# A change to a kernel

A Trainium2 kernel in raw Bass. Each change is traced through the code before it is run; then its result is given, and at the end why.

## The inputs

From the reference program:

~~~python
D_MODEL = 1024
BATCH = 1
SEQ = 512
DEPTH = 1
GRID_W = 64
CTX_LEN = 256
N_HEADS = 8
N_KV_HEADS = 2
HEAD_DIM = 64
GQA_GROUP = N_HEADS // N_KV_HEADS
ATT_WIDTH = N_HEADS * HEAD_DIM
KV_WIDTH = N_KV_HEADS * HEAD_DIM
CONV_WIDTH = D_MODEL - ATT_WIDTH
CONV_GROUPS = 8
CONV_K = 3
WINDOW = 128
BLOCK = 128
ROPE_THETA = 10000.0
N_EXPERTS = 16
EC_CAPACITY_FACTOR = 2
D_EXPERT = 1024
EPS = 1e-6
IN_WIDTH = ATT_WIDTH + 2 * KV_WIDTH + 3 * CONV_WIDTH
SPLIT_POINTS = [ATT_WIDTH, ATT_WIDTH + KV_WIDTH, ATT_WIDTH + 2 * KV_WIDTH,
                ATT_WIDTH + 2 * KV_WIDTH + CONV_WIDTH, ATT_WIDTH + 2 * KV_WIDTH + 2 * CONV_WIDTH]
DEPTH_2 = 2
N_MIXERS = 2
N_POOL_LAYERS = (DEPTH_2 + 1) // 2
N_MLA_LAYERS = DEPTH_2 // 2
POOL_WINDOWS = (2, 4, 8, 16)
N_POOL_GROUPS = len(POOL_WINDOWS)
POOL_GROUP = D_MODEL // N_POOL_GROUPS
N_HEADS_2 = D_MODEL // 128
QK_NOPE = 128
QK_ROPE = 64
QK_HEAD = QK_NOPE + QK_ROPE
V_HEAD = 128
Q_LORA = 3 * D_MODEL // 4
Q_BLOCK = 128
def setup_inputs(seed=0):
    out = dict(first_inputs(seed))
    for name, value in second_inputs(seed + 1).items():
        if name != "x":
            out[name + "_2"] = value
    return out
def setup_inputs(seed=0):
    import zlib
    import numpy as np
    out = dict(_drawn_inputs(seed))
    spreads = {}
    factors = {'ctx': 3.254,
     'b_ada': 4.1,
     'sink': 8.0,
     'g_ffn': 2.806,
     'mla_q_norm_2': 8.0,
     'mla_kv_norm_2': 7.184,
     'mla_q_head_norm_2': 8.0,
     'mla_k_head_norm_2': 8.0}
    for name, (base, spread) in spreads.items():
        noise = np.random.default_rng([zlib.crc32(name.encode()), seed]).standard_normal(out[name].shape)
        drawn = base * np.exp(spread * noise) if base else spread * noise
        out[name] = __import__('jax').numpy.asarray(drawn.astype(out[name].dtype))
    for name, factor in factors.items():
        out[name] = (out[name] * factor).astype(out[name].dtype)
    return out
~~~

## The kernel

This version passes the check below. Parts that the changes do not touch are left out, as marked.

~~~python
from contextlib import ExitStack
import numpy as np
import concourse.bass as bass
from concourse import mybir
F32 = mybir.dt.float32
F32R = mybir.dt.float32r
I32 = mybir.dt.int32
ALU = mybir.AluOpType
ACT = mybir.ActivationFunctionType
AX_X = mybir.AxisListType.X
P = 128
T = 512
C = 256
D = 1024
KD = D // P
H, HD = 8, 64
NB = T // P
E, SLOTS = 16, 64
PAIRS = E // 2
F2 = 2816
KF = F2 // P
# ... lines 22 to 26 left out
STAGE = 4
WIDE = HALF_KF * P
RING = 12
# ... lines 30 to 33 left out
COL, NCOLS = {}, 0
for _n, _k in _names:
    COL[_n] = (NCOLS, _k)
# ... lines 37 to 46 left out
def window_means():
    i, j = np.arange(P)[:, None], np.arange(P)[None, :]
    first, rest, before, low = [], [], [], []
    for w in WINDOWS:
        inside = (i <= j) & (j < i + w)
        count = np.minimum(np.arange(P) + 1, w).astype(np.float32)
        whole = (inside / count - (i == j)).astype(np.float32)
        high = (whole.view(np.int32) & np.int32(-4096)).view(np.float32)
# ... lines 55 to 95 left out
def build(nc, A, out):
    st = ExitStack()
    with st:
        def sem(name):
            return st.enter_context(nc.semaphore(name))
        base = 16512
        def place(name, shape, dt, at):
            return nc.alloc_sbuf_tensor_at(name, shape, dt, offset=base + at)
        def up(n):
            return (n + 31) // 32 * 32
        KB = 1024
        TILE = T * 4
        X0, HH, HL, G = 0, 16 * KB, 32 * KB, 48 * KB
        ST = G + KF * 2 * TILE
        WH = ST + STAGE * WIDE * 4
        WL = WH + 2 * WIDE * 4
        TM = WL + 2 * WIDE * 4
        CO = TM + 11 * TILE
        x = place("x", [P, KD, T], F32, X0)
        hH = place("hH", [P, KD, T], F32R, HH)
        hL = place("hL", [P, KD, T], F32R, HL)
        stage = place("stage", [P, STAGE, WIDE], F32, ST)
        wH = place("wH", [P, 2, WIDE], F32R, WH)
        wL = place("wL", [P, 2, WIDE], F32R, WL)
        std = place("std", [P, T], F32, TM)
        rstd = place("rstd", [P, T], F32, TM + TILE)
        ssq = place("ssq", [P, T], F32, TM + 2 * TILE)
        sq = place("sq", [P, 2, T], F32, TM + 3 * TILE)
        hraw = place("hraw", [P, 2, T], F32, TM + 5 * TILE)
        sg = place("sg", [P, 2, T], F32, TM + 7 * TILE)
        gf = place("gf", [P, 2, T], F32, TM + 9 * TILE)
        cols = place("cols", [P, NCOLS], F32, CO)
        tabs = place("tabs", [P, NTAB], F32, CO + up(NCOLS * 4))
        c2 = CO + up(NCOLS * 4) + up(NTAB * 4)
        ones = place("ones", [P, P], F32, c2)
        eps = place("eps", [P, 1], F32, c2 + 512)
        mod = place("mod", [P, 64], F32, c2 + 544)
        gain1 = place("gain1", [P, 3 * KD], F32, c2 + 544 + 256)
        stat = place("stat", [P, 64], F32, c2 + 544 + 256 + 96)
# ... lines 135 to 149 left out
        window = place("window", [P, 3 * P], F32, G + 85 * KB)
        catH, catL = hH, hL
        ring = place("ring", [P, 2 * RING, 1024], F32, G + 24 * KB)
        h2 = place("h2", [P, KD, T], F32, HH)
        h2t = place("h2t", [P, NB, D], F32, HL)
        pos = place("pos", [E, T], F32, G)
        afT = place("afT", [E, T], F32, G + 2 * KB)
        work = place("work", [E, 2, T], F32, G + 4 * KB)
        xs = place("xs", [P, D], F32, G)
# ... lines 159 to 164 stand in the diff
        pickgT = place("pickgT", [P, T], F32, TM + 9 * TILE)
        af = place("af", [P, NB, E], F32, TM + 4 * TILE)
        posT = place("posT", [P, NB, E], F32, TM + 4 * TILE + 256)
        top = place("top", [E, 8, 8], F32, TM + 4 * TILE + 512)
        wr = place("wr", [P, KD, E], F32, TM + 7 * TILE)
        gH = place("gH", [P, KF, T], F32R, G)
        gL = place("gL", [P, KF, T], F32R, G + KF * TILE)
        tokH = place("tokH", [P, NB, D], F32R, G)
# ... lines 173 to 198 left out
        pb = [st.enter_context(nc.psum_tensor(f"pb{i}", [P, 512], F32)) for i in range(8)]
        def col(name, k=0):
            return cols[:, COL[name][0] + k:COL[name][0] + k + 1]
        def tab(name, n=None):
            a, k = TAB[name]
            return tabs[:, a:a + (n or k)]
# ... lines 205 to 210 left out
        mod_summed, mod_ready, gain_ready = sem("mod_summed"), sem("mod_ready"), sem("gain_ready")
        strip_landed = [sem(f"strip_landed{i}") for i in range(STAGE)]
        strip_hi, strip_lo, strip_used = sem("strip_hi"), sem("strip_lo"), sem("strip_used")
        out_taken = sem("out_taken")
        sq_done, ssq_done, norm_summed = sem("sq_done"), sem("ssq_done"), sem("norm_summed")
        std_done, rstd_done = sem("std_done"), sem("rstd_done")
        x_normed, rstd_both = sem("x_normed"), sem("rstd_both")
        h_raw, h_hi, h_lo = sem("h_raw"), sem("h_hi"), sem("h_lo")
# ... lines 219 to 231 left out
        exp_landed = [sem(f"exp_landed{i}") for i in range(RING)]
        exp_used = sem("exp_used")
        pick_ready, pickg_ready, pg_turned, pgT_ready = sem("pick_ready"), sem("pickg_ready"), sem("pg_turned"), sem("pgT_ready")
        gathered, xs_act, xs_dve, xs_turned = sem("gathered"), sem("xs_act"), sem("xs_dve"), sem("xs_turned")
# ... lines 236 to 241 stand in the diff
        hq_sq, hq_summed, hq_std, hq_rstd, hq_out = sem("hq_sq"), sem("hq_summed"), sem("hq_std"), sem("hq_rstd"), sem("hq_out")
        kr_cleared, gained, select_loaded, spread = sem("kr_cleared"), sem("gained"), sem("select_loaded"), sem("spread")
        out_stored = sem("out_stored")
        W_IN, W_OUT, FFN1A = 0, 18, 26
        NFFN = 2 * KF + 2 * KD
        POOL = FFN1A + NFFN
# ... lines 248 to 256 left out
        width = [KD * P] * FFN1A
# ... lines 258 to 261 left out
        T_OUT, T_FFN1A = 18, 26
        T_POOL = T_FFN1A + KF + KD
        T_FFN2A = T_POOL + KD
        T_FFN1B = T_FFN2A + KF + KD
        T_MIN = T_FFN1B + KF + KD
        T_MQ = T_MIN + 9
        T_MK = T_MQ + 12
        T_MV = T_MK + 8
        T_MOUT = T_MV + 8
        T_FFN2B = T_MOUT + KD
# ... lines 272 to 277 stand in the diff
        FOLDED = [q in (NFIN, N1A, NMA, N2A, N1B, NMB, NQL, N2B) for q in range(12)]
        RAW0 = [sum(k for r, k in enumerate(KT[:q]) if not FOLDED[r]) for q in range(12)]
        HI0 = [sum(k for r, k in enumerate(KT[:q]) if r != N1A) for q in range(12)]
        LO0 = [sum(k for r, k in enumerate(KT[:q]) if IS_SPLIT[r]) for q in range(12)]
        SCALE1 = float(HD) ** -0.5
        SCALE2 = float(NOPE + ROPE) ** -0.5
        UNITS = [(n, a, j) for n in range(NB) for a in range(4) for j in range(2)]
        def keys(n):
            return max(0, n - 1) * P, min(NB, n + 2) * P
        def block_at(u):
            return u // 8 if 0 <= u < len(UNITS) and u % 8 == 7 else None
        GAIN = {N1A: "ffn1a", NMA: "mixa", N2A: "ffn2a", N1B: "ffn1b", NMB: "mixb", N2B: "ffn2b"}
# ... lines 290 to 295 stand in the diff
            return 2 * (tile % 2)
        def shifted(n, it, by=4):
            return n if it is None else it * by + n
# ... lines 299 to 302 left out
        ROT_AT = {1: 0, 3: 1, 4: 2, 5: 3, 6: 4}
        def b_units(u):
            return min(max(u - 8, 0), 16)
# ... lines 306 to 313 stand in the diff
        @block.sync
        def _(sp):
            sp.dma_start(cols[:, :], A["cols"]).then_inc(cols_loaded, 16)
            def ada(a):
                if 4 <= a < 20:
                    sp.wait_ge(ada_used, a - 3)
                elif a >= 20:
                    sp.wait_ge(ada_added, a - 19)
# ... lines 322 to 324 left out
            def strip(n, src, it=None):
                if n >= STAGE:
                    sp.wait_ge(strip_lo, shifted(n - STAGE + 1, it))
                sp.dma_start(stage[:, n % STAGE, 0:width[n]], src).then_inc(strip_landed[n % STAGE], 16)
# ... lines 329 to 359 left out
            for n in range(8):
                strip(W_OUT + n, A["w_out"][n])
                if n == 3:
                    sp.wait_ge(rope_done, 5)
                    sp.wait_ge(cat_lo, 4)
                    sp.dma_start(wr[:, :, :], A["w_router"].rearrange("p (k e) -> p k e", k=KD)).then_inc(wr_loaded, 16)
            def experts(d, it):
                w = 2 * (d % RING)
                sp.dma_start(ring[:, w:w + 2, :], A["experts"][it, d].rearrange("p (e f) -> p e f", e=2)).then_inc(exp_landed[d % RING], 16)
            sp.wait_ge(pv_done, NB)
            sp.wait_ge(pt_act, 32)
            sp.wait_ge(att_lo, NB)
            sp.wait_ge(cat_lo, 4)
            for d in range(8):
                experts(d, 0)
            sp.wait_ge(strip_lo, FFN1A)
            sp.wait_ge(strip_used, FFN1A)
            for d in range(8, RING):
                experts(d, 0)
            with sp.Fori(0, PAIRS - 1) as i:
# ... lines 380 to 389 stand in the diff
                strip(POOL + n, A["pool_w"][POOL_STRIP[n]])
            sp.wait_ge(strip_used, POOL)
            sp.dma_start(band_raw[:, :], A["tabs"][:, NTAB:NTAB + NBAND]).then_inc(band_loaded, 16)
            ffn(FFN2A, 1)
            ffn(FFN1B, 2)
            for n in range(9):
                strip(M_IN + n, A["mla_in"][n])
            sp.wait_ge(strip_used, M_IN)
            sp.dma_start(posi[:, :], A["positions"]).then_inc(pos_loaded, 16)
            sp.dma_start(select[:, :, :], A["select"].rearrange("h (k p) -> h k p", p=P)).then_inc(select_loaded, 16)
# ... lines 400 to 403 left out
            sp.wait_ge(h_lo, LO0[N2B])
            sp.dma_start(cmask[:, :], A["causal"]).then_inc(mask_loaded, 16)
            for n in range(8):
                strip(M_OUT + n, A["mla_out"][n])
            ffn(FFN2B, 3)
            for m in range(KD):
                sp.wait_ge(out_taken, T_FFN2B + KF + m + 1)
                sp.dma_start(out[:, m * T:(m + 1) * T], x[:, m, :]).then_inc(out_stored, 16)
            sp.wait_ge(out_stored, 16 * KD)
        @block.gpsimd
# ... lines 414 to 426 stand in the diff
            pool.wait_ge(sq_done, SQ0[N2B])
            pool.memset(kr[:, :, :], 0.0).then_inc(kr_cleared, 1)
        @block.scalar
        def _(act):
            def hi(n, it=None):
                if n >= N_STRIPS:
# ... lines 433 to 441 stand in the diff
                act.activation(sq[:, (SQ0[q] + k) % 2, 0:WID[q]], src, ACT.Square).then_inc(sq_done, 1)
            def root(q, features):
                act.wait_ge(norm_summed, q + 1)
                act.wait_ge(ones_set, 2)
                if q:
                    act.wait_ge(rstd_done, q)
                act.activation(std[:, 0:WID[q]], pb[6][:, 0:WID[q]], ACT.Sqrt, bias=eps[:, 0:1], scale=1.0 / features)\
                   .then_inc(std_done, 1)
            def norm_hi(q, dst, shift=None):
                for k in range(KT[q]):
                    act.wait_ge(h_raw, RAW0[q] + k + 1)
                    src = hraw[:, (RAW0[q] + k) % 2, 0:WID[q]]
# ... lines 454 to 458 left out
            def prepare(q, k, src, gain, it=None):
                g = k if it is None else it * 2 + k
                act.wait_ge(ssq_done, shifted(SS0[q] + k, it, 2) if k or it is not None else SS0[q])
                act.activation(sq[:, (SQ0[q] + k) % 2, :], src[:, g, :], ACT.Square).then_inc(sq_done, 1)
                a = COL[gain][0]
                scale = cols[:, a + k:a + k + 1] if it is None else cols[:, bass.ds(it * 2 + (a + k), 1)]
                dst = (nH if q == NQL else hH)[:, g, :]
                act.activation(dst, src[:, g, :], ACT.Copy, scale=scale).then_inc(h_hi, 1)
            def ffn(n0, t0, f, q):
                def inner(tile, it):
                    act.wait_ge(gate_ready, shifted(f * KF + tile + 1, it, 2))
                    act.activation(sg[:, tile % 2, :], hraw[:, tile % 2, :], ACT.Silu).then_inc(silu_done, 1)
                    act.wait_ge(g_raw, shifted(f * KF + tile + 1, it, 2))
                    dst = gH[:, tile, :] if it is None else gH[:, it * 2 + tile, :]
                    act.activation(dst, gf[:, tile % 2, :], ACT.Copy).then_inc(g_hi, 1)
                def tiles(e, it):
                    hi(n0 + e + 2, it)
                    hi(n0 + e + 3, it)
                    inner(e // 2, it)
# ... lines 478 to 499 stand in the diff
                d0, q1 = n0 + 2 * KF, q + 1
                def added(m, it):
                    act.wait_ge(out_taken, shifted(t0 + KF + m + 1, it, 2))
                    if FOLDED[q1]:
                        prepare(q1, m, x, GAIN[q1], it)
                    else:
                        act.wait_ge(ssq_done, shifted(SS0[q1] + m, it, 2) if m or it is not None else SS0[q1])
                        src = x[:, m, :] if it is None else x[:, it * 2 + m, :]
                        act.activation(sq[:, (SQ0[q1] + m) % 2, :], src, ACT.Square).then_inc(sq_done, 1)
# ... lines 509 to 605 left out
            def silu(it, p):
                act.wait_ge(exp_used, count(it, p, 24, 16))
                for half in range(2):
                    act.activation(sil[:, half * 512:(half + 1) * 512], pb[half][:, :], ACT.Silu).then_inc(sil_done, 1)
            def hidden_turned(it, p):
                act.wait_ge(hid_turned, count(it, p, 2, 1))
                act.activation(hidT[:, 0:4, :], pb[0][:, :].rearrange("p (k s) -> p k s", k=4), ACT.Copy).then_inc(hidT_act, 1)
            def expert_out(it, p):
                act.wait_ge(exp_used, count(it, p, 24, 24))
                act.activation(xs[:, 0:512], pb[4][:, :], ACT.Copy).then_inc(y_act, 1)
                act.wait_ge(pg_turned, count(it, p, 1, 1))
                act.activation(pickgT[:, :], pb[6][:, :], ACT.Copy).then_inc(pgT_ready, 1)
            tokens_out(None, 0)
            tokens_turned(None, 0)
            with act.Fori(0, PAIRS - 1) as i:
                silu(i, 0)
                tokens_out(i, 1)
                hidden_turned(i, 0)
                tokens_turned(i, 1)
# ... lines 625 to 644 stand in the diff
            act.wait_ge(norm_summed, NMA + 1)
            act.activation(stat[:, 0:NB], pb[7][:, 0:NB], ACT.Sqrt, bias=eps[:, 0:1], scale=1.0 / D).then_inc(std_done, 1)
            def token_hi(half):
                act.wait_ge(strip_used, POOL + 2 * half + 2)
                act.wait_ge(rstd_done, NMA + 1)
                for i in range(NB):
                    act.activation(tokH[:, i, 512 * half:512 * half + 512], pb[POOL_BANKS[half][i]][:, :], ACT.Copy,
                                   scale=stat[:, NB + i:NB + i + 1]).then_inc(tok_hi, 1)
# ... lines 653 to 718 left out
            def turn_out(u):
# ... lines 720 to 723 left out
                act.activation(pT2[h % 2][:, 0:b + 1, b * P:(b + 1) * P],
                               pb[2 + u % 2][:, 0:(b + 1) * P].rearrange("p (k q) -> p k q", q=P), ACT.Copy).then_inc(pt_act, 1)
            def head_out(h):
                act.wait_ge(pv_done, NB + h + 1)
                act.activation(oH[:, h, :], pb[4 + h % 2][:, :], ACT.Copy).then_inc(att_hi, 1)
# ... lines 729 to 738 left out
        def _(pe):
            def three(ps, lhs, rhs, first, last):
                (lh, ll), (rh, rl) = lhs, rhs
                pe.matmul(ps, lh, rh, start=first, stop=False)
# ... lines 743 to 749 stand in the diff
                    pe.wait_ge(std_done, q)
                else:
                    pe.wait_ge(ones_set, 2)
                pe.matmul(pb[6][:, 0:WID[q]], ones[:, :], ssq[:, 0:WID[q]], start=True, stop=True).then_inc(norm_summed, 1)
            def whole(n, tile, kt, high, low, lows_of=None, c0=0, used=True, at=None, free=None):
                pe.wait_ge(strip_lo, n + 1)
                if at is None:
# ... lines 757 to 759 left out
                for k in range(kt):
                    if lows_of is not None:
                        pe.wait_ge(h_lo, lows_of + k + 1)
                    mm = three(pb[bank(tile) if at is None else at][:, :], weights(n, c0 + k * P), (high[:, k, :], low[:, k, :]),
                               k == 0, k == kt - 1)
                if used:
                    mm.then_inc(strip_used, 1)
# ... lines 767 to 788 left out
            for s in range(18):
# ... lines 790 to 802 left out
                if s in ROT_AT:
                    r = ROT_AT[s]
                    src = kT[:, 0:T] if r == 0 else qT[:, r - 1, :]
# ... lines 806 to 829 left out
            def att_turn(u):
                tiles = len(kv_tiles[UNITS[u][0]])
# ... lines 832 to 841 left out
            def att_values(n):
# ... lines 843 to 849 left out
                tiles = len(kv_tiles[n])
# ... lines 851 to 907 left out
            def scatter(it, p, k):
                if k == 0:
                    pe.wait_ge(pgT_ready, count(it, p, 1, 1))
                    pe.wait_ge(y_act, count(it, p, 1, 1))
                if k == 4:
                    pe.wait_ge(y_dve, count(it, p, 1, 1))
                if k >= 2:
                    pe.wait_ge(x_added, count(it, p, KD, k - 1))
                pe.matmul(pb[7 - k % 2][:, :], xs[:, k * P:(k + 1) * P], pickgT[:, :], start=True, stop=True).then_inc(scattered, 1)
            def gate_up(it, p):
                for k in range(KD):
# ... lines 919 to 921 left out
                    for g in range(2):
# ... lines 923 to 929 left out
                        mm.then_inc(exp_used, 1)
# ... lines 931 to 933 left out
            def turn_hidden(it, p):
                for half in range(2):
                    pe.wait_ge(hid_done, count(it, p, 2, half + 1))
                    for k in range(4):
                        c = (4 * half + k) * P
                        mm = pe.transpose(pb[half][:, k * P:(k + 1) * P], hid[:, c:c + P], tab("ident"))
                    mm.then_inc(hid_turned, 1)
            def down(it, p):
                for k in range(8):
                    if k == 0:
                        pe.wait_ge(hidT_act, count(it, p, 1, 1))
# ... lines 945 to 951 stand in the diff
                                           ring[:, 2 * (d % RING) + j, half * 512:(half + 1) * 512],
                                           start=(k == 0), stop=(k == 7))
                    mm.then_inc(exp_used, 1)
                pe.wait_ge(pickg_ready, count(it, p, 1, 1))
                for k in range(NB):
                    mm = pe.transpose(pb[6][:, k * P:(k + 1) * P], pickg[:, k, :], tab("ident"))
# ... lines 958 to 961 left out
            with pe.Fori(0, PAIRS - 1) as i:
                gather(i, 1)
                turn_hidden(i, 0)
                turn_tokens(i, 1)
                down(i, 0)
                gate_up(i, 1)
# ... lines 968 to 979 stand in the diff
                            pe.wait_ge(out_taken, T_POOL + 5 if f == 1 and waits else shifted(t0 + tile - 1, it, 2))
                        for k in range(KD):
                            if waits and part == 0:
                                pe.wait_ge(h_lo, lows + k + 1)
                            mm = three(pb[bank(t0 + tile) + part][:, :], weights(n, k * P), (hH[:, k, :], hL[:, k, :]), k == 0, k == KD - 1)
                        mm.then_inc(strip_used, 1)
                def outer(m, it):
                    t = t0 + KF + m
                    for half in range(2):
                        n = n0 + 2 * KF + 2 * m + half
                        pe.wait_ge(strip_lo, shifted(n + 1, it))
                        pe.wait_ge(g_lo, f * KF + HALF_KF * (half + 1))
                        if half == 0:
                            pe.wait_ge(out_taken, shifted(t - 1, it, 2))
                        for k in range(HALF_KF):
# ... lines 995 to 1005 stand in the diff
                with pe.Fori(0, KD // 2) as i:
                    outer(0, i)
                    outer(1, i)
            ffn(*ffns[0])
            def token_product(g):
                half = g // 2
                high, low = (w[:, (POOL + g) % 2, 0:4 * P].rearrange("p (m k c) -> p m k c", m=2, k=2) for w in (wH, wL))
                pe.wait_ge(strip_lo, POOL + g + 1)
                if g == 2:
                    pe.wait_ge(out_taken, T_POOL)
                for i in range(NB):
                    if g == 2 and i == 3:
                        pe.wait_ge(std_done, NMA + 1)
                    for k in range(2):
                        if i == 0:
                            pe.wait_ge(h_lo, LO0[NMA] + 2 * g + k + 1)
# ... lines 1022 to 1030 left out
            def window_mean(m):
# ... lines 1032 to 1037 left out
                for i in range(NB):
                    c = (BAND_REST if i else BAND_FIRST) + P * g
                    high, low = tokH[:, i, m * P:(m + 1) * P], tokL[:, i, m * P:(m + 1) * P]
# ... lines 1041 to 1166 left out
        def _(dve):
            def lo(n, it=None):
                if n >= N_STRIPS:
# ... lines 1170 to 1185 stand in the diff
            def norm_low(q, src, gain, high, low, shift=None):
                w = WID[q]
                dve.wait_ge(rstd_done, q + 1)
                for k in range(KT[q] + 1):
                    if k < KT[q]:
                        if q or k >= 2:
                            dve.wait_ge(h_hi, HI0[q] + max(k - 1, 0))
                            dve.wait_ge(h_lo, LO0[q] + (max(k - 1, 0) if low is not None else 0))
                        dve.scalar_tensor_tensor(out=hraw[:, (RAW0[q] + k) % 2, 0:w], in0=src[:, k, :], scalar=gain(k),
                                                 in1=rstd_of[q][:, 0:w], op0=ALU.mult, op1=ALU.mult).then_inc(h_raw, 1)
# ... lines 1196 to 1204 left out
            def lowered(q, k, src, gain, it=None):
                g = k if it is None else it * 2 + k
                a = COL[gain][0]
                scale = cols[:, a + k:a + k + 1] if it is None else cols[:, bass.ds(it * 2 + (a + k), 1)]
                high, low = (nH, nL) if q == NQL else (hH, hL)
# ... lines 1210 to 1225 left out
            def mod_take(b):
                dve.wait_ge(mod_summed, b + 1)
                bias = cols[:, COL["b_ada"][0] + 8 * b:COL["b_ada"][0] + 8 * b + 8]
# ... lines 1229 to 1246 left out
            bias = cols[:, COL["b_ada"][0]:COL["b_ada"][0] + 16]
# ... lines 1248 to 1263 left out
            for s in range(18):
# ... lines 1265 to 1276 left out
                else:
                    i, part = divmod(s - 6, 3)
# ... lines 1279 to 1390 left out
            dve.reciprocal(stat[:, 12:16], stat[:, 8:12]).then_inc(lmax, 1)
            dve.wait_ge(lmax, 3)
            for i in range(NB):
                dve.tensor_scalar(af[:, i, :], af[:, i, :], stat[:, 12 + i:13 + i], None, ALU.mult).then_inc(aff_ready, 1)
# ... lines 1395 to 1404 left out
            dve.tensor_tensor_scan(afT[:, :], work[:, 1, :], work[:, 1, :], 0.0, ALU.add, ALU.max).then_inc(top_step, 1)
            dve.wait_ge(top_step, 19)
            dve.tensor_tensor(pos[:, :], afT[:, :], work[:, 1, :], ALU.mult).then_inc(top_step, 1)
# ... lines 1408 to 1413 stand in the diff
                for k in range(NB):
                    for j in range(2):
                        e = slice(2 * p + j, 2 * p + j + 1) if it is None else bass.ds(it * 2 + (2 * p + j), 1)
                        o = (pickg if weighted else pick)[:, k, 64 * j:64 * j + 64]
                        if weighted:
                            ins = dve.tensor_scalar(o, tab("slot"), posT[:, k, e], af[:, k, e], ALU.is_equal, ALU.mult)
                        else:
                            ins = dve.tensor_scalar(o, tab("slot"), posT[:, k, e], None, ALU.is_equal)
                ins.then_inc(pickg_ready if weighted else pick_ready, 1)
            def tokens_out(it, p):
                dve.wait_ge(gathered, count(it, p, 2, 2))
                dve.tensor_copy(xs[:, 512:1024], pb[7][:, :]).then_inc(xs_dve, 1)
            def tokens_turned(it, p):
                dve.wait_ge(xs_turned, count(it, p, 2, 2))
                dve.tensor_copy(xsT[:, 4:8, :], pb[3][:, :].rearrange("p (k s) -> p k s", k=4)).then_inc(xsT_dve, 1)
            def hidden(it, p):
                for half in range(2):
                    dve.wait_ge(sil_done, count(it, p, 2, half + 1))
                    c = half * 512
                    dve.tensor_tensor(hid[:, c:c + 512], sil[:, c:c + 512], pb[2 + half][:, :], ALU.mult).then_inc(hid_done, 1)
# ... lines 1434 to 1454 stand in the diff
            with dve.Fori(0, PAIRS - 1) as i:
                dve.wait_ge(gathered, count(i, 0, 2, 2))
                picks(i, 1, False)
# ... lines 1458 to 1462 left out
                expert_out(i, 0)
            hidden(None, PAIRS - 1)
            hidden_turned(None, PAIRS - 1)
            picks(None, PAIRS - 1, True)
            clear(NFIN)
            def both(k):
# ... lines 1469 to 1483 stand in the diff
                    dve.wait_ge(strip_used, shifted(n0 + 2 * tile + 2, it))
                    b, s, c = bank(t0 + tile), tile % 2, f * KF + tile
                    dve.tensor_tensor(hraw[:, s, :], pb[b][:, :], rstd[:, :], ALU.mult).then_inc(gate_ready, 1)
                    dve.wait_ge(strip_lo, shifted(n0 + 2 * tile + 3, it))
                    dve.tensor_tensor(gf[:, s, :], pb[b + 1][:, :], rstd[:, :], ALU.mult).then_inc(out_taken, 1)
                    dve.wait_ge(out_taken, shifted(t0 + tile + 1, it, 2))
                    dve.wait_ge(silu_done, shifted(c + 1, it, 2))
                    dve.tensor_tensor(gf[:, s, :], gf[:, s, :], sg[:, s, :], ALU.mult).then_inc(g_raw, 1)
                    dve.wait_ge(g_hi, shifted(c + 1, it, 2))
                    g = tile if it is None else it * 2 + tile
                    dve.tensor_tensor(gL[:, g, :], gf[:, s, :], gH[:, g, :], ALU.subtract).then_inc(g_lo, 1)
                def tiles(e, it):
                    lo(n0 + e + 2, it)
                    lo(n0 + e + 3, it)
                    inner(e // 2, it)
# ... lines 1499 to 1524 stand in the diff
                if q1 < 12:
                    clear(q1)
                def outer(m, it):
                    dve.wait_ge(strip_used, shifted(d0 + 2 * m + 2, it))
                    g = m if it is None else it * 2 + m
                    dve.scalar_tensor_tensor(out=x[:, g, :], in0=pb[bank(t0 + KF + m)][:, :], scalar=0.5, in1=x[:, g, :],
                                             op0=ALU.mult, op1=ALU.add).then_inc(out_taken, 1)
# ... lines 1532 to 1619 left out
            def head_scale(n):
# ... lines 1621 to 1627 left out
                else:
                    h = n - 12
                    part = slice(64 * (h % 2), 64 * (h % 2) + 64)
# ... lines 1631 to 1695 left out
def kernel(**inputs):
# ... lines 1697 to 1717 left out
        for part in (1, 2, 0):
# ... lines 1719 to 1728 left out
    experts = _np.concatenate([_np.stack(by_tile[:2], 2).reshape(PAIRS, 16, P, 2, 1024), by_tile[2]], 1)
# ... lines 1730 to 1778 left out
~~~

## The check

Each version is built for the chip and then run in the instruction-level simulator with its race detector on. The run must end, and the outputs must be finite and agree with the reference within bounds. A version can fail by a data race, a semaphore race, a deadlock, NaN or inf, wrong values, a read of memory that it has not written, or a refusal by the build. The simulator fills memory that was never written with NaN and refuses most reads of bytes that still belong to an earlier tile. The race detector takes semaphore waits and drains, with what follows from them, as order. Queue order serves between TensorE's matmuls and transposes, except in the row-tile case below; on another engine it does not order a compute instruction's write after an earlier compute instruction's read, whatever the distance. It also counts as data races, when nothing orders them, two engines on one PSUM bank and 32-partition quadrant, reads included; two matmuls from different row tiles of one tiling mode into one bank and quadrant; and two Pool instructions in which different Q7 cores both read or both write the same 16 partitions, the cores being counted from each operand's start partition. A wait on an engine's compute instruction covers its earlier compute instructions. Most reads of SBUF or PSUM bytes last written under another tensor's name are refused, padding included.

## Change 1, to the kernel above

~~~diff
--- before.py
+++ after.py
@@ -159,6 +159,10 @@
         xsT = place("xsT", [P, KD, P], F32, G + 4 * KB)
         sil = place("sil", [P, 1024], F32, G + 8 * KB)
         hid = place("hid", [P, 1024], F32, G + 12 * KB)
+        firstH = place("firstH", [P, 2, KD * P], F32R, G + 56 * KB)
+        firstL = place("firstL", [P, 2, KD * P], F32R, G + 64 * KB)
+        squares = place("squares", [P, KD, T], F32, G + 72 * KB)
+        ssq_final = place("ssq_final", [P, T], F32, G + 4 * KB)
         hidT = place("hidT", [P, 8, P], F32, G + 16 * KB)
         pick = place("pick", [P, NB, P], F32, G + 20 * KB)
         pickg = place("pickg", [P, NB, P], F32, G + 22 * KB)
@@ -236,6 +240,7 @@
         xsT_act, xsT_dve, sil_done, hid_done = sem("xsT_act"), sem("xsT_dve"), sem("sil_done"), sem("hid_done")
         hid_turned, hidT_act, hidT_dve = sem("hid_turned"), sem("hidT_act"), sem("hidT_dve")
         y_act, y_dve, scattered, x_added = sem("y_act"), sem("y_dve"), sem("scattered"), sem("x_added")
+        final_added, both_step, both_spread = sem("final_added"), sem("both_step"), sem("both_spread")
         band_loaded, band_ready = sem("band_loaded"), sem("band_ready")
         tok_hi, tok_lo, pooled = sem("tok_hi"), sem("tok_lo"), sem("pooled")
         pos_loaded, mask_loaded, angle, sines = sem("pos_loaded"), sem("mask_loaded"), sem("angle"), sem("sines")
@@ -272,6 +277,7 @@
         NX, NCTX, NH2, NFIN, N1A, NMA, N2A, N1B, NMB, NQL, NKL, N2B = range(12)
         KT = [KD] * 9 + [KQ, KKV, KD]
         WID = [T, C] + [T] * 10
+        KT[N1A] = 0
         SQ0 = [sum(KT[:q]) for q in range(12)]
         SS0 = [sum(KT[:q]) + q for q in range(12)]
         IS_SPLIT = [q not in (NH2, N1A) for q in range(12)]
@@ -290,6 +296,10 @@
         OUTS = [n if n <= 12 else 12 + 2 * (n - 12) for n in range(21)]
         def head_at(u):
             return u // NB if 0 <= u < MH * NB and u % NB == NB - 1 else None
+        def halves(n):
+            if FFN1A <= n < FFN1A + 2:
+                return firstH[:, n - FFN1A, :], firstL[:, n - FFN1A, :]
+            return wH[:, n % 2, 0:width[n]], wL[:, n % 2, 0:width[n]]
         def count(it, before, per, n):
             return before * per + n if it is None else it * per + (before * per + n)
         def bank(tile):
@@ -306,8 +316,8 @@
         rstd_of = [rstd[:, :]] * 12
         rstd_of[NCTX] = sg[:, 0, :]
         rstd_of[NQL] = rstd_q[:, :]
-        rstd_of[NFIN] = sg[:, 0, :]
-        both_gains = stat[:, 56:64]
+        both_gains, final_squared = stat[:, 56:64], stat[:, 48:56]
+        LAST = (PAIRS - 1) * 24
         kv_tiles = {n: [4, 5] + list(range(keys(n)[0] // P, keys(n)[1] // P)) for n in range(NB)}
         ffns = [(FFN1A, T_FFN1A, 0, N1A), (FFN2A, T_FFN2A, 1, N2A), (FFN1B, T_FFN1B, 2, N1B), (FFN2B, T_FFN2B, 3, N2B)]
         block = st.enter_context(nc.Block())
@@ -380,10 +390,12 @@
                 for d in range(24):
                     sp.wait_ge(exp_used, i * 24 + (d + 1))
                     experts((d + RING) % 24, i + (d + RING) // 24)
-            for d in range(24 - RING):
-                sp.wait_ge(exp_used, (PAIRS - 1) * 24 + d + 1)
+            for d in range(8):
+                sp.wait_ge(exp_used, LAST + d + 1)
                 experts(d + RING, PAIRS - 1)
-            sp.wait_ge(exp_used, PAIRS * 24)
+            for d in range(4):
+                sp.wait_ge(exp_used, LAST + RING + d + 1)
+                sp.dma_start(ring[:, 2 * d:2 * d + 2, :], A["experts"][PAIRS - 1, 20 + d].rearrange("p (e f) -> p e f", e=2)).then_inc(exp_landed[d], 16)
             ffn_tiles(FFN1A, 0, None)
             ffn(FFN1A, 0, start=1)
             for n in range(4):
@@ -414,13 +426,6 @@
         def _(pool):
             pool.memset(ones[:, :], 1.0).then_inc(ones_set, 1)
             pool.memset(eps[:, :], EPS).then_inc(ones_set, 1)
-            def squares(q):
-                for k in range(KD):
-                    pool.wait_ge(sq_done, SQ0[q] + k + 1)
-                    pool.wait_ge(ssq_done, SS0[q] + k + 1)
-                    pool.tensor_tensor(ssq[:, :], ssq[:, :], sq[:, (SQ0[q] + k) % 2, :], ALU.add).then_inc(ssq_done, 1)
-            squares(NFIN)
-            squares(N1A)
             pool.wait_ge(band_loaded, 16)
             pool.tensor_copy(band[:, :], band_raw[:, :]).then_inc(band_ready, 1)
             pool.wait_ge(h_lo, LO0[N2B])
@@ -433,9 +438,13 @@
                     return
                 landed = 16 * (n // STAGE + 1)
                 act.wait_ge(strip_landed[n % STAGE], shifted(landed, it, 16))
-                if n >= 2:
+                if FFN1A <= n < FFN1A + 2:
+                    act.wait_ge(exp_used, LAST + 18)
+                elif FFN1A + 2 <= n < FFN1A + 4 and it is None:
+                    act.wait_ge(strip_used, FFN1A)
+                elif n >= 2:
                     act.wait_ge(strip_used, shifted(n - 1, it))
-                act.activation(wH[:, n % 2, 0:width[n]], stage[:, n % STAGE, 0:width[n]], ACT.Copy).then_inc(strip_hi, 1)
+                act.activation(halves(n)[0], stage[:, n % STAGE, 0:width[n]], ACT.Copy).then_inc(strip_hi, 1)
             def square(q, k, src):
                 if SS0[q] + k >= 2:
                     act.wait_ge(ssq_done, SS0[q] + (k if k >= 2 else 0))
@@ -478,22 +487,14 @@
                     hi(n0 + e + 4, it)
                     hi(n0 + e + 5, it)
                     inner(e // 2 + 1, it)
-                def first_tiles():
-                    hi(n0 + 4)
-                    hi(n0 + 5)
-                    inner(0, None)
-                    inner(1, None)
                 if f:
                     hi(n0 + 2)
                     hi(n0 + 3)
-                root(q, D)
-                if f == 0:
-                    first_tiles()
-                else:
+                    root(q, D)
                     hi(n0 + 4)
-                    inner(0, None)
-                    hi(n0 + 5)
-                    inner(1, None)
+                inner(0, None)
+                hi(n0 + 5)
+                inner(1, None)
                 with act.Fori(1, KF // 2 - 1) as i:
                     tiles(0, i)
                 tiles(2 * KF - 4, None)
@@ -625,20 +626,25 @@
                 expert_out(i, 0)
             silu(None, PAIRS - 1)
             hidden_turned(None, PAIRS - 1)
-            expert_out(None, PAIRS - 1)
             hi(FFN1A)
             hi(FFN1A + 1)
-            act.wait_ge(gain_ready, 6)
+            expert_out(None, PAIRS - 1)
+            act.wait_ge(gain_ready, 7)
+            act.wait_ge(exp_used, LAST + 20)
             for k in range(KD):
                 act.wait_ge(x_added, (PAIRS - 1) * KD + k + 1)
-                square(NFIN, k, x[:, k, :])
                 act.activation(hH[:, k, :], x[:, k, :], ACT.Copy, scale=both_gains[:, k:k + 1]).then_inc(h_hi, 1)
-            hi(FFN1A + 2)
-            root(NFIN, D)
-            hi(FFN1A + 3)
-            for k in range(KD):
-                act.wait_ge(x_normed, k + 1)
-                square(N1A, k, x[:, k, :])
+                act.activation(squares[:, k, :], x[:, k, :], ACT.Square).then_inc(sq_done, 1)
+                if k == 3:
+                    hi(FFN1A + 2)
+                if k == 5:
+                    hi(FFN1A + 3)
+            act.activation(stat[:, 24:25], eps[:, 0:1], ACT.Sqrt)
+            hi(FFN1A + 4)
+            act.wait_ge(norm_summed, NFIN + 1)
+            act.activation(stat[:, 0:4], pb[7][:, 0:NB], ACT.Sqrt, bias=eps[:, 0:1], scale=1.0 / D).then_inc(std_done, 1)
+            act.wait_ge(both_step, 2)
+            act.activation(stat[:, 12:16], stat[:, 8:12], ACT.Sqrt, bias=eps[:, 0:1], scale=1.0 / D).then_inc(std_done, 1)
             ffn(*ffns[0])
             hi(POOL + 2)
             hi(POOL + 3)
@@ -743,7 +749,8 @@
                 pe.matmul(ps, lh, rl, start=False, stop=False)
                 return pe.matmul(ps, ll, rh, start=False, stop=last)
             def weights(n, c, w=P):
-                return wH[:, n % 2, c:c + w], wL[:, n % 2, c:c + w]
+                high, low = halves(n)
+                return high[:, c:c + w], low[:, c:c + w]
             def norm_sum(q):
                 pe.wait_ge(ssq_done, SS0[q] + KT[q] + 1)
                 if q:
@@ -945,7 +952,11 @@
                     if k == 4:
                         pe.wait_ge(hidT_dve, count(it, p, 1, 1))
                     d = 16 + k
-                    pe.wait_ge(exp_landed[d % RING], count(it, p, 16 * 24 // RING, 16 * (d // RING + 1)))
+                    if it is None and k >= 4:
+                        d = k - 4
+                        pe.wait_ge(exp_landed[d], 16 * (24 // RING * PAIRS + 1))
+                    else:
+                        pe.wait_ge(exp_landed[d % RING], count(it, p, 16 * 24 // RING, 16 * (d // RING + 1)))
                     for half in range(2):
                         for j in range(2):
                             mm = pe.matmul(pb[4 + half][64 * j:64 * j + 64, :], hidT[:, k, 64 * j:64 * j + 64],
@@ -968,12 +979,38 @@
                 pe.wait_ge(x_added, count(i, 0, KD, KD))
             turn_hidden(None, PAIRS - 1)
             down(None, PAIRS - 1)
+            for k in range(3):
+                scatter(None, PAIRS - 1, k)
+            pe.wait_ge(strip_lo, FFN1A + 2)
             for k in range(KD):
-                scatter(None, PAIRS - 1, k)
+                pe.wait_ge(h_lo, LO0[NFIN] + k + 1)
+                for part in range(2):
+                    mm = three(pb[bank(T_FFN1A) + part][:, :], weights(FFN1A + part, k * P), (hH[:, k, :], hL[:, k, :]), k == 0, k == KD - 1)
+                    if k == KD - 1:
+                        mm.then_inc(strip_used, 1)
+                if k + 3 < KD:
+                    scatter(None, PAIRS - 1, k + 3)
+            def final_sums():
+                pe.wait_ge(ssq_done, SS0[NFIN] + KD + 1)
+                for i in range(NB):
+                    mm = pe.matmul(pb[7][:, i:i + 1], ssq[:, i * P:(i + 1) * P], ones[:, 0:1], start=True, stop=True)
+                mm.then_inc(norm_summed, 1)
+                pe.wait_ge(ssq_done, SS0[NMA])
+                for i in range(NB):
+                    mm = pe.matmul(pb[4][:, i:i + 1], ssq_final[:, i * P:(i + 1) * P], ones[:, 0:1], start=True, stop=True)
+                mm.then_inc(norm_summed, 1)
+            def both_rows():
+                for r in range(2):
+                    pe.wait_ge(both_step, 3 + NB * (r + 1))
+                    for i in range(NB):
+                        mm = pe.matmul(pb[6 - r][:, i * P:(i + 1) * P], ones[:, :], sq[:, r, i * P:(i + 1) * P], start=True, stop=True)
+                    mm.then_inc(both_spread, 1)
             def ffn(n0, t0, f, q):
-                lows = LO0[NFIN if f == 0 else q]
+                lows = LO0[q]
                 def inner(tile, it, waits):
                     for part in range(2):
+                        if f == 0 and tile == 1 and part == 1:
+                            final_sums()
                         n = n0 + 2 * tile + part
                         pe.wait_ge(strip_lo, shifted(n + 1, it))
                         if part == 0:
@@ -995,11 +1032,12 @@
                             g = half * HALF_KF + k
                             mm = three(pb[bank(t)][:, :], weights(n, k * P), (gH[:, g, :], gL[:, g, :]), g == 0, g == KF - 1)
                         mm.then_inc(strip_used, 1)
-                inner(0, None, True)
-                norm_sum(NFIN if f == 0 else q)
+                if f:
+                    inner(0, None, True)
+                    norm_sum(q)
                 inner(1, None, False)
                 if f == 0:
-                    norm_sum(q)
+                    both_rows()
                 with pe.Fori(0, KF // 2 - 1) as i:
                     inner(2, i, False)
                     inner(3, i, False)
@@ -1170,16 +1208,17 @@
                     return
                 dve.wait_ge(strip_hi, shifted(n + 1, it))
                 w = width[n]
-                dve.tensor_tensor(wL[:, n % 2, 0:w], stage[:, n % STAGE, 0:w], wH[:, n % 2, 0:w], ALU.subtract).then_inc(strip_lo, 1)
+                high, low = halves(n)
+                dve.tensor_tensor(low, stage[:, n % STAGE, 0:w], high, ALU.subtract).then_inc(strip_lo, 1)
             def clear(q):
                 if q:
                     dve.wait_ge(norm_summed, q)
                 dve.memset(ssq[:, :], 0.0).then_inc(ssq_done, 1)
-            def add(q, k, it=None):
+            def add(q, k, it=None, src=None):
                 dve.wait_ge(sq_done, shifted(SQ0[q] + k + 1, it, 2))
                 dve.wait_ge(ssq_done, shifted(SS0[q] + k + 1, it, 2))
                 w = WID[q]
-                dve.tensor_tensor(ssq[:, 0:w], ssq[:, 0:w], sq[:, (SQ0[q] + k) % 2, 0:w], ALU.add).then_inc(ssq_done, 1)
+                dve.tensor_tensor(ssq[:, 0:w], ssq[:, 0:w], sq[:, (SQ0[q] + k) % 2, 0:w] if src is None else src, ALU.add).then_inc(ssq_done, 1)
             def invert(q):
                 dve.wait_ge(std_done, q + 1)
                 dve.reciprocal(rstd_of[q][:, 0:WID[q]], std[:, 0:WID[q]]).then_inc(rstd_done, 1)
@@ -1408,6 +1447,8 @@
             dve.wait_ge(pos_turned, 1)
             dve.tensor_copy(posT[:, :, :], pb[5][:, 0:NB * E].rearrange("p (i e) -> p i e", i=NB)).then_inc(posT_ready, 1)
             dve.wait_ge(posT_ready, 1)
+            final_gain = cols[:, COL["g_final"][0]:COL["g_final"][0] + KD]
+            dve.tensor_tensor(final_squared, final_gain, final_gain, ALU.mult).then_inc(gain_ready, 1)
             dve.tensor_tensor(both_gains, cols[:, COL["g_final"][0]:COL["g_final"][0] + KD],
                               cols[:, COL["ffn1a"][0]:COL["ffn1a"][0] + KD], ALU.mult).then_inc(gain_ready, 1)
             def picks(it, p, weighted):
@@ -1434,21 +1475,18 @@
             def hidden_turned(it, p):
                 dve.wait_ge(hid_turned, count(it, p, 2, 2))
                 dve.tensor_copy(hidT[:, 4:8, :], pb[1][:, :].rearrange("p (k s) -> p k s", k=4)).then_inc(hidT_dve, 1)
-            def expert_out(it, p, each=None):
+            def expert_out(it, p):
                 dve.wait_ge(exp_used, count(it, p, 24, 24))
                 dve.tensor_copy(xs[:, 512:1024], pb[5][:, :]).then_inc(y_dve, 1)
                 for k in range(KD):
                     dve.wait_ge(scattered, count(it, p, KD, k + 1))
                     dve.scalar_tensor_tensor(out=x[:, k, :], in0=pb[7 - k % 2][:, :], scalar=mod[:, 40 + k:41 + k], in1=x[:, k, :],
                                              op0=ALU.mult, op1=ALU.add).then_inc(x_added, 1)
-                    if each:
-                        if k == 2:
-                            lo(FFN1A)
-                            lo(FFN1A + 1)
+                    if it is None:
                         if k:
-                            each(k - 1)
-                if each:
-                    each(KD - 1)
+                            both(k - 1)
+                        if k >= 2:
+                            add(NFIN, k - 2, src=squares[:, k - 2, :])
             picks(None, 0, False)
             tokens_out(None, 0)
             tokens_turned(None, 0)
@@ -1469,15 +1507,45 @@
                 dve.wait_ge(h_hi, HI0[NFIN] + k + 1)
                 dve.scalar_tensor_tensor(out=hL[:, k, :], in0=x[:, k, :], scalar=both_gains[:, k:k + 1], in1=hH[:, k, :],
                                          op0=ALU.mult, op1=ALU.subtract).then_inc(h_lo, 1)
-            expert_out(None, PAIRS - 1, each=both)
+            lo(FFN1A)
+            lo(FFN1A + 1)
+            expert_out(None, PAIRS - 1)
+            both(KD - 1)
+            for k in (KD - 2, KD - 1):
+                add(NFIN, k, src=squares[:, k, :])
             lo(FFN1A + 2)
-            invert(NFIN)
+            for k in range(KD):
+                gain = final_squared[:, k:k + 1]
+                if k == 0:
+                    dve.tensor_scalar(ssq_final[:, :], squares[:, 0, :], gain, None, ALU.mult).then_inc(final_added, 1)
+                else:
+                    dve.wait_ge(final_added, k)
+                    dve.scalar_tensor_tensor(out=ssq_final[:, :], in0=squares[:, k, :], scalar=gain, in1=ssq_final[:, :],
+                                             op0=ALU.mult, op1=ALU.add).then_inc(final_added if k < KD - 1 else ssq_done, 1)
             lo(FFN1A + 3)
+            r1, r2, r12 = stat[:, 4:8], stat[:, 16:20], stat[:, 20:24]
+            dve.wait_ge(std_done, NFIN + 1)
+            dve.reciprocal(r1, stat[:, 0:4]).then_inc(rstd_done, 1)
             dve.wait_ge(rstd_done, NFIN + 1)
-            dve.wait_ge(h_lo, LO0[NFIN] + KD)
-            clear(N1A)
-            for k in range(KD):
-                dve.scalar_tensor_tensor(out=x[:, k, :], in0=x[:, k, :], scalar=col("g_final", k), in1=rstd_of[NFIN],
+            dve.wait_ge(norm_summed, N1A + 1)
+            dve.tensor_tensor(stat[:, 8:12], pb[4][:, 0:NB], r1, ALU.mult).then_inc(both_step, 1)
+            dve.wait_ge(both_step, 1)
+            dve.tensor_tensor(stat[:, 8:12], stat[:, 8:12], r1, ALU.mult).then_inc(both_step, 1)
+            dve.wait_ge(std_done, N1A + 1)
+            dve.reciprocal(r2, stat[:, 12:16]).then_inc(rstd_done, 1)
+            dve.wait_ge(rstd_done, N1A + 1)
+            dve.tensor_tensor(r12, r1, r2, ALU.mult).then_inc(both_step, 1)
+            dve.wait_ge(both_step, 3)
+            for r, column in enumerate((r12, r1)):
+                for i in range(NB):
+                    dve.tensor_scalar(sq[:, r, i * P:(i + 1) * P], tab("ident"), column[:, i:i + 1], None, ALU.mult).then_inc(both_step, 1)
+            lo(FFN1A + 4)
+            dve.wait_ge(both_spread, 1)
+            dve.tensor_copy(rstd[:, :], pb[6][:, :]).then_inc(rstd_both, 1)
+            dve.wait_ge(rstd_both, 1)
+            def normed(k):
+                dve.wait_ge(both_spread, 2)
+                dve.scalar_tensor_tensor(out=x[:, k, :], in0=x[:, k, :], scalar=col("g_final", k), in1=pb[5][:, :],
                                          op0=ALU.mult, op1=ALU.mult).then_inc(x_normed, 1)
             def ffn(n0, t0, f, q):
                 def inner(tile, it):
@@ -1499,26 +1567,23 @@
                     lo(n0 + e + 4, it)
                     lo(n0 + e + 5, it)
                     inner(e // 2 + 1, it)
-                def first_tiles():
-                    lo(n0 + 4)
-                    lo(n0 + 5)
-                    inner(0, None)
-                    inner(1, None)
                 if f:
                     lo(n0 + 2)
                     lo(n0 + 3)
-                invert(q)
-                dve.wait_ge(rstd_done, q + 1)
+                    invert(q)
+                    dve.wait_ge(rstd_done, q + 1)
+                    lo(n0 + 4)
+                inner(0, None)
+                lo(n0 + 5)
+                inner(1, None)
                 if f == 0:
-                    dve.tensor_tensor(rstd[:, :], rstd[:, :], rstd_of[NFIN], ALU.mult).then_inc(rstd_both, 1)
-                    dve.wait_ge(rstd_both, 1)
-                    first_tiles()
-                else:
-                    lo(n0 + 4)
-                    inner(0, None)
-                    lo(n0 + 5)
-                    inner(1, None)
-                with dve.Fori(1, KF // 2 - 1) as i:
+                    for k in range(4):
+                        normed(k)
+                    tiles(4, None)
+                    for k in range(4, KD):
+                        normed(k)
+                    dve.wait_ge(x_normed, KD)
+                with dve.Fori(2 if f == 0 else 1, KF // 2 - 1) as i:
                     tiles(0, i)
                 tiles(2 * KF - 4, None)
                 d0, q1 = n0 + 2 * KF, q + 1
~~~

### Trace

1. Hunks in order.
 - New SBUF names at G+56K (`firstH`), G+64K (`firstL`), G+72K (`squares`) and G+4K (`ssq_final`), and three semaphores.
 - `KT[N1A] = 0`; `halves(n)`; `final_squared` in stat 48:56; `rstd_of[NFIN]` override dropped.
 - SP: last pair's entries 20..23 go to ring slots 0..3, and the wait for all of `exp_used` goes.
 - Pool: squares sums removed.
 - ACT: `hi` waits, `squares`, small Sqrts, order of `ffn`.
 - PE: `down` waits, first FFN tile interleaved with scatters, `final_sums` (banks 7, 4), `both_rows` (banks 6, 5).
 - DVE: `lo`, `add` with src, `ssq_final` chain, r1, r2, r12, diagonals in `sq`, `normed`, loop start 2.

2. Map. TILE is 2 KB and KF is 22. gH is G+0..44K, gL G+44..88K, stage G+88..110K, wH G+110..121K, wL G+121..132K. The ring is G+24..120K, 8 KB per slot. So `firstH` is slot 4, `firstL` slot 5, `squares` slots 6 and 7 (16 KB). Stage lies over slots 8..10 and wH over 10 and 11.

3. Expert loads. The first SP loop runs d=0..7 and loads entries 12..19 into slots 0..7, the last after `exp_used` >= LAST+8. The next four wait LAST+13..LAST+16, so entries 12..15 have left slots 0..3. Slots 0..3 received 2 loads for each of 8 pairs, 256 counts; the extra one makes 272. `16 * (24 // RING * PAIRS + 1)` = 272. Entries 16..19 still wait 256 on semaphores 4..7. `down` sets d = k-4, so the ring index follows. Each earlier load was consumed before the next was issued, so no two loads share a count.

4. Does a strip DMA hit live ring data once the full wait is gone? Slots 8..11 hold entries 8..11 of the last pair, read by LAST+12. SP has waited LAST+16 first. Strips 26..29 need only `strip_lo` 23..26. Closed by `sp.wait_ge(exp_used, LAST + RING + d + 1)`.

5. `hi(26)`, `hi(27)` wait LAST+18: entries 16 and 17 are consumed, slots 4 and 5 free. DVE's `lo` follows through `strip_hi`. `squares` comes after LAST+20, which frees slots 6 and 7. wH for 28 and 29 is written after the same wait, so slots 10 and 11 are free; `strip_used` 26 frees strips 24 and 25 in wH and wL. `hi(30)` waits `strip_used` 29, meaning 28 is consumed. Those hold.

6. Deadlock at the end of the expert work? DVE does hidden, hidden_turned and weighted picks before `lo(26)`; PE needs nothing more of DVE to reach LAST+24. ACT does hidden_turned before `hi(26)`. PE scatters 0..2; scatter 2 needs `x_added` 1. Product k=0 needs `both(0)`, issued by DVE at k=1 after scatter 1. Product k=1 needs `both(1)` at k=2 after scatter 2. Product k=2 needs `both(2)` at k=3 after scatter 3, issued behind product 0. Product 4 precedes scatter 7; it needs `both(4)` at DVE k=5, after scatter 5, issued behind product 2. ACT's `hi(28)`, `hi(29)` wait nothing from this loop. `add(k-2)` needs a square ACT made after `x_added` k-1. The chain advances.

7. Banks 0 and 1 for the first tile: last readers are ACT and DVE in hidden_turned, and `down` waits `hidT_act` and `hidT_dve`. Banks 2 and 3 were read by silu-product work that `hid_done` covers. Two interleaved groups sit in separate banks; the scatters use 6 and 7.

8. Counters. SS0[N1A] = SS0[NFIN]+9 and SS0[NMA] = SS0[N1A]+1. DVE gives clear plus 8 adds, then the last `ssq_final` step gives the one more. `final_added` takes 1..7. `norm_summed`, `std_done` and `rstd_done` each get two increments, for NFIN and N1A. SQ0, HI0, LO0 and RAW0 agree: N1A was already out of the last three, and SQ0 loses 8 as ACT does. `gain_ready` becomes 7 with one new increment; DVE's reads of both gain vectors are covered through ACT's `h_hi`.

9. PE `final_sums` sits before tile 1 part 1. Part 0 needs `strip_lo` 29, given by `lo(28)` before the chain; it gives `strip_used` 29, letting ACT's `hi(30)` go. DVE then does `lo(29)`, waits `std_done`, r1, both_step 1 and 2; ACT answers with the second Sqrt. No cycle. Bank 7's last scatter (k=6) was read before the final add. Bank 4 was read before `y_act`. ACT reads 7 while PE writes 4: distinct banks. The column matmuls each start and finish alone, so cleared bits cost nothing.

10. `both_step` is 3, then 4..7 and 8..11; PE waits 7 and 11. Output is ones.T @ diag, giving r12 on every partition in bank 6 and r1 in bank 5. Bank 6 was last read by `x_added` k=7 and `pickgT`. Algebra: the weighted sum times r1 squared gives the second mean square; r12 = r1*r2. Correct.

11. Does the diagonal in `sq[:, 1]` destroy `af` and `posT` (TM+4 TILE) while read? Picks incremented `pickg_ready`, PE waited, and DVE waited `scattered`. ACT's next `sq` write for NMA comes after `out_taken` of the down tiles, past PE's `both_rows`.

12. `ssq_final` at G+4K replaces xsT, read by the last gate_up; gH[2] comes after PE's later strips. gL tiles 6..21 cover `firstH`, `firstL` and `squares`, all consumed by PE or waited through `norm_summed`. gH[0], over xs, follows all scatters.

13. `normed` rewrites x in place. ACT's reads are covered by DVE's waits on `sq_done`; DVE's own reads in `both` by PE waiting `h_lo` before `norm_summed`. That replaces the removed `h_lo` wait. Operands: one PSUM input each, as the Trainium skill's PSUM page allows. Before the loop, `dve.wait_ge(x_normed, KD)` orders the later residual add.

14. FFN order. ACT: `hi(30)`, inner 0, `hi(31)`, inner 1, loop from 1. DVE: `lo(30)`, inner 0, `lo(31)`, inner 1, `tiles(4, None)` = tiles 2 and 3, loop 2..9, then the tail. PE's loop covers tiles 2..21. For tile 2 the wait `strip_lo` 33 is met by `lo(32)`, issued after tile 0's gL write, so gf slot 0 is safe.

15. Stat columns 24 and 48:56 may have hidden users; the lines are left out, as are the total semaphore count and any other `gain_ready` waits. Printed uses show no conflict. Pool's next work waits `band_loaded`, itself after `strip_used` POOL.

16. No fault found. The riskiest access is the strips and `firstH`/`squares` written over ring slots while the last pair is still in progress; LAST+16, LAST+18 and LAST+20 close it. The forecast is that the version passes, with residual doubt from omitted lines.

Verdict before the run: it passes the check (chance of passing: 83 in 100).

### Result

The version passed the check. It also gave the right result on a Trainium2 chip.

## Why change 1 passed

A near version failed with a data race:

~~~text
PsumBankConflict: PSUM bank conflict (core 0): Activation READ(pb7) and the earlier PE WRITE(pb7) both use PSUM bank 7, partitions 0-31, and nothing orders them: the earlier instruction is PE instruction #2198 and engine Activation is only synchronized with PE instructions through #2194.
Prior Instruction I-4659 :  PE Matmult out=[dt.float32@pb7_set+7:[[512, 128], [1, 1]]] in=[dt.float32@ones_64_set:[[128, 128], [1, 1]], dt.float32@ssq_final_97_set+384:[[512, 128], [1, 128]]] start_tensor_calc=True stop_tensor_calc=True tile_size=(128, 128) tile_position=(0, 0)  update:S[norm_summed]++1
[cut]
~~~

From that version to this one:

~~~diff
--- before.py
+++ after.py
@@ -998,5 +998,5 @@
                 pe.wait_ge(ssq_done, SS0[NMA])
                 for i in range(NB):
-                    mm = pe.matmul(pb[7][:, NB + i:NB + i + 1], ssq_final[:, i * P:(i + 1) * P], ones[:, 0:1], start=True, stop=True)
+                    mm = pe.matmul(pb[4][:, i:i + 1], ssq_final[:, i * P:(i + 1) * P], ones[:, 0:1], start=True, stop=True)
                 mm.then_inc(norm_summed, 1)
             def both_rows():
@@ -1529,5 +1529,5 @@
             dve.wait_ge(rstd_done, NFIN + 1)
             dve.wait_ge(norm_summed, N1A + 1)
-            dve.tensor_tensor(stat[:, 8:12], pb[7][:, NB:2 * NB], r1, ALU.mult).then_inc(both_step, 1)
+            dve.tensor_tensor(stat[:, 8:12], pb[4][:, 0:NB], r1, ALU.mult).then_inc(both_step, 1)
             dve.wait_ge(both_step, 1)
             dve.tensor_tensor(stat[:, 8:12], stat[:, 8:12], r1, ALU.mult).then_inc(both_step, 1)
~~~

The easiest place to break is the pair of column sums in `final_sums`. PE writes the first four into `pb[7]` and increments `norm_summed`. That releases ACT's Sqrt of `pb[7][:, 0:NB]`. The second four matmuls wait only `pe.wait_ge(ssq_done, SS0[NMA])`, which DVE supplies from `squares` without needing that Sqrt, so nothing orders them after ACT's read.

The line that keeps this safe is `pb[4][:, i:i + 1]`: the concurrent write is in another bank. DVE reads it after `dve.wait_ge(norm_summed, N1A + 1)`. Bank 4's earlier reader, ACT in `expert_out`, is covered by PE's `y_act` wait before the first scatter.

The near version wrote columns `NB + i` of `pb[7]`. Its message names PE #2198 at `pb7_set+7`, reading `ssq_final` from 384: the fourth matmul of the second group. ACT was synchronized only through #2194, which fits the last matmul of the first group. The ACT instruction is cut; it is likely the Sqrt.

The deciding rule is in the message and in the Trainium skill's PSUM page: two engines on one bank and 32-partition quadrant must be ordered even at disjoint columns. That page reports a hardware error and bad data for such overlaps. The near version on a chip: not run.

The trace in hindsight. The forecast was right. Step 9 decided it: "ACT reads 7 while PE writes 4: distinct banks" is exactly what the near version lacked. The recount agrees: 272 for the extra loads, `both_step` targets 7 and 11, strips 26 to 29 needing `strip_lo` 23 to 26, and `gL` tiles 6 to 21. Step 16 ranked the ring overlay as riskiest; its exp_used waits hold, though the near failure lay in the banks. Step 15 left hidden `stat` users, the semaphore total and other `gain_ready` waits open; the pass shows that none of them fails the check.

To carry over. When two small PE results are produced one after the other and another engine reads the first without waiting for the second, check that the second goes to a different PSUM bank or 32-partition quadrant, or waits for that read; disjoint columns of one bank and quadrant do not suffice.
